# A change to a kernel

A Trainium2 kernel in raw Bass for eight cores. Each change is traced through the code before it is run; then its result is given, and at the end why.

## The reference

~~~python
import math
import jax, jax.numpy as jnp
from jax import lax
import numpy as np
D_MODEL = 2048
BATCH = 4
SEQ = 2048
DEPTH = 1
DA_HEADS = 8
DA_HEAD_DIM = 64
D_ATTN = DA_HEADS * 2 * DA_HEAD_DIM
ROPE_THETA = 500000.0
ROT_DIM = DA_HEAD_DIM // 4
Q_BLOCK = 128
D_CONV = 1024
CONV_WIDTH = 31
NORM_EPS = 1e-6
SUBLN_EPS = 1e-5
LN_EPS = 1e-5
SPLITS = (D_ATTN, D_ATTN, D_ATTN, D_ATTN, 2 * D_CONV, D_CONV, D_MODEL, D_MODEL)
D_IN = D_ATTN * 4 + 2 * D_CONV + D_CONV + 2 * D_MODEL
kernel_name = 'hybrid_diffattn_conformer_gated_merge'
def lambda_init_fn(layer):
    return 0.8 - 0.6 * math.exp(-0.3 * layer)
def rms_norm(x, w, eps):
    xf = x.astype(jnp.float32)
    y = xf * lax.rsqrt(jnp.mean(xf * xf, axis=-1, keepdims=True) + eps)
    return (y * w.astype(jnp.float32)).astype(x.dtype)
def layer_norm(x, g, b, eps):
    xf = x.astype(jnp.float32)
    mu = jnp.mean(xf, axis=-1, keepdims=True)
    xc = xf - mu
    var = jnp.mean(xc * xc, axis=-1, keepdims=True)
    y = xc * lax.rsqrt(var + eps) * g.astype(jnp.float32) + b.astype(jnp.float32)
    return y.astype(x.dtype)
def partial_rotary(x, positions):
    half = ROT_DIM // 2
    inv_freq = ROPE_THETA ** (-jnp.arange(0, ROT_DIM, 2, dtype=jnp.float32) / ROT_DIM)
    ang = positions.astype(jnp.float32)[:, None] * inv_freq[None, :]
    cos = jnp.cos(ang)[None, :, None, None, :]
    sin = jnp.sin(ang)[None, :, None, None, :]
    xf = x.astype(jnp.float32)
    x1 = xf[..., :half]
    x2 = xf[..., half:ROT_DIM]
    r1 = (x1 * cos - x2 * sin).astype(x.dtype)
    r2 = (x2 * cos + x1 * sin).astype(x.dtype)
    return jnp.concatenate([r1, r2, x[..., ROT_DIM:]], axis=-1)
def diff_attention(q, k, v, lam):
    B, S, H, _, d = q.shape
    nb = S // Q_BLOCK
    scale = d ** -0.5
    qb = q.reshape(B, nb, Q_BLOCK, H, 2, d).transpose(1, 0, 2, 3, 4, 5)
    kpos = jnp.arange(S)
    neg = jnp.finfo(jnp.float32).min
    def block(args):
        qblk, i = args
        s = jnp.einsum('bqhcd,bkhcd->bhcqk', qblk, k,
                       preferred_element_type=jnp.float32) * scale
        qpos = i * Q_BLOCK + jnp.arange(Q_BLOCK)
        mask = qpos[:, None] >= kpos[None, :]
        s = jnp.where(mask, s, neg)
        p = jax.nn.softmax(s, axis=-1)
        a = p[:, :, 0] - lam * p[:, :, 1]
        return jnp.einsum('bhqk,bkhe->bqhe', a.astype(v.dtype), v)
    o = lax.map(block, (qb, jnp.arange(nb)))
    return o.transpose(1, 0, 2, 3, 4).reshape(B, S, H, 2 * d)
def causal_depthwise_conv(u, w, b):
    c = u.shape[-1]
    y = lax.conv_general_dilated(
        u, w[:, None, :].astype(u.dtype), window_strides=(1,),
        padding=[(CONV_WIDTH - 1, 0)], dimension_numbers=('NWC', 'WIO', 'NWC'),
        feature_group_count=c)
    return y + b.astype(u.dtype)
def setup_inputs(seed: int = 0) -> dict:
    key = jax.random.key(seed)
    ks = jax.random.split(key, 20)
    f32 = jnp.float32
    L = DEPTH
    def nrm(k, shape, scale):
        return jax.random.normal(k, shape, f32) * scale
    return {
        'x': jax.random.normal(ks[0], (BATCH, SEQ, D_MODEL), f32),
        'norm_pre_w': 1.0 + nrm(ks[1], (L, D_MODEL), 0.01),
        'w_in': nrm(ks[2], (L, D_MODEL, D_IN), D_MODEL ** -0.5),
        'lambda_q1': nrm(ks[3], (L, DA_HEAD_DIM), 0.1),
        'lambda_k1': nrm(ks[4], (L, DA_HEAD_DIM), 0.1),
        'lambda_q2': nrm(ks[5], (L, DA_HEAD_DIM), 0.1),
        'lambda_k2': nrm(ks[6], (L, DA_HEAD_DIM), 0.1),
        'subln_w': 1.0 + nrm(ks[7], (L, 2 * DA_HEAD_DIM), 0.01),
        'w_o_attn': nrm(ks[8], (L, D_ATTN, D_MODEL), D_ATTN ** -0.5),
        'b_glu': nrm(ks[9], (L, 2 * D_CONV), 0.01),
        'w_dw': nrm(ks[10], (L, CONV_WIDTH, D_CONV), CONV_WIDTH ** -0.5),
        'b_dw': nrm(ks[11], (L, D_CONV), 0.01),
        'ln_g': 1.0 + nrm(ks[12], (L, D_CONV), 0.01),
        'ln_b': nrm(ks[13], (L, D_CONV), 0.01),
        'w_pw2': nrm(ks[14], (L, D_CONV, D_MODEL), D_CONV ** -0.5),
        'b_pw2': nrm(ks[15], (L, D_MODEL), 0.01),
        'w_out': nrm(ks[16], (L, D_MODEL, D_MODEL), D_MODEL ** -0.5),
        'norm_post_w': 1.0 + nrm(ks[17], (L, D_MODEL), 0.01),
    }
def reference(x, norm_pre_w, w_in, lambda_q1, lambda_k1, lambda_q2, lambda_k2, subln_w,
              w_o_attn, b_glu, w_dw, b_dw, ln_g, ln_b, w_pw2, b_pw2, w_out, norm_post_w):
    B, S, _ = x.shape
    positions = jnp.arange(S)
    split_points = [int(p) for p in np.cumsum(SPLITS)[:-1]]
    for l in range(DEPTH):
        h = rms_norm(x, norm_pre_w[l], NORM_EPS)
        proj = h @ w_in[l]
        q, k, v, z_a, u_glu, z_c, ga, gc = jnp.split(proj, split_points, axis=-1)
        q = partial_rotary(q.reshape(B, S, DA_HEADS, 2, DA_HEAD_DIM), positions)
        k = partial_rotary(k.reshape(B, S, DA_HEADS, 2, DA_HEAD_DIM), positions)
        v = v.reshape(B, S, DA_HEADS, 2 * DA_HEAD_DIM)
        lam_init = lambda_init_fn(l)
        lam = (jnp.exp(jnp.sum(lambda_q1[l].astype(jnp.float32) * lambda_k1[l].astype(jnp.float32)))
               - jnp.exp(jnp.sum(lambda_q2[l].astype(jnp.float32) * lambda_k2[l].astype(jnp.float32)))
               + lam_init)
        o = diff_attention(q, k, v, lam)
        o = rms_norm(o, subln_w[l], SUBLN_EPS) * (1.0 - lam_init)
        o = o.reshape(B, S, D_ATTN) * jax.nn.silu(z_a)
        y_attn = o @ w_o_attn[l]
        u = u_glu + b_glu[l]
        u = u[..., :D_CONV] * jax.nn.sigmoid(u[..., D_CONV:])
        u = causal_depthwise_conv(u, w_dw[l], b_dw[l])
        u = layer_norm(u, ln_g[l], ln_b[l], LN_EPS)
        u = jax.nn.silu(u) * jax.nn.silu(z_c)
        y_conv = u @ w_pw2[l] + b_pw2[l]
        m = jax.nn.sigmoid(ga) * y_attn + jax.nn.sigmoid(gc) * y_conv
        out = m @ w_out[l]
        x = x + rms_norm(out, norm_post_w[l], NORM_EPS)
    return x
~~~

## The kernel

This version passes the check below. Parts that the changes do not touch are left out, as marked.

~~~python
import math
from contextlib import ExitStack
import numpy as np
import ml_dtypes
import concourse.bass as bass
import concourse.mybir as mybir
from concourse.bass_utils import run_bass_kernel_spmd
F32 = mybir.dt.float32
BF16 = mybir.dt.bfloat16
I32 = mybir.dt.int32
AF = mybir.ActivationFunctionType
ALU = mybir.AluOpType
# ... lines 13 to 17 left out
C_Q, C_K, C_V, C_ZA, C_GLU, C_ZC, C_GA, C_GC = 0, 1024, 2048, 3072, 4096, 6144, 7168, 9216
# ... lines 19 to 23 left out
class Trk:
# ... lines 25 to 37 left out
    def _wait(self, e, key, val):
# ... lines 39 to 43 left out
        self.prog[e].append(('wait', key, val))
# ... lines 45 to 70 left out
    def op(self, e, fn, reads=(), writes=(), sig=True):
        self._deps(e, reads, writes)
        if sig:
            self.cnt[e] += 1
            tok = (e, self.cnt[e])
            if e == 'pe':
                self.pe_dirty = False
        else:
            tok = (e, self.cnt[e] + 1)
            if e == 'pe':
                self.pe_dirty = True
        self.prog[e].append(('op', fn, sig))
        self._record(tok, reads, writes)
        return tok
    def dma(self, e, out, in_, reads=(), writes=(), key=None):
        assert key is not None
# ... lines 87 to 89 left out
        self.dcnt[key] = self.dcnt.get(key, 0) + 16
        self.prog[e].append(('dma', (out, in_), key))
# ... lines 92 to 94 left out
    def handover(self, olds, news):
        best = {}
        for o in olds:
            tk = self.lastw.get(o)
            toks = list(self.readers.get(o, ()))
            if tk is not None:
                toks.append(tk)
            for k, v in toks:
                best[k] = max(best.get(k, 0), v)
        for n in news:
            merged = dict(best)
            for k, v in self.readers.get(n, ()):
                merged[k] = max(merged.get(k, 0), v)
            self.readers[n] = list(merged.items())
# ... lines 109 to 111 left out
    def check(self):
# ... lines 113 to 115 left out
        while progress:
            progress = False
            for e in self.ENG:
                p = self.prog[e]
                while ptr[e] < len(p):
                    it = p[ptr[e]]
                    if it[0] == 'wait':
                        if val.get(it[1], 0) < it[2]:
                            break
                    elif it[0] == 'op':
                        if it[2]:
                            val[e] = val.get(e, 0) + 1
                    else:
                        val[it[2]] = val.get(it[2], 0) + 16
# ... lines 130 to 147 left out
def emit(nc, half_d, progs):
    for t in progs:
        t.check()
    def run(e, eng):
        half = eng.value_load(half_d[0:1, 0:1])
        with eng.If(half < 1):
# ... lines 154 to 156 left out
    with nc.Block() as block:
        @block.tensor
        def _(eng):
            run('pe', eng)
        @block.scalar
        def _(eng):
            run('act', eng)
        @block.vector
        def _(eng):
            run('dve', eng)
        @block.gpsimd
        def _(eng):
            run('pool', eng)
        @block.sync
        def _(eng):
            run('sp', eng)
def panel_cols():
    def rng(c, n=256):
        return list(range(c, c + n))
    def dims(c, j):
        return [c + 64 * hc + 8 * jj + d for jj in (2 * j, 2 * j + 1) for hc in range(16) for d in range(8)]
# ... lines 178 to 191 stand in the diff
        self.half = half
        if half == 0:
            self.first, self.no, self.halo, self.nx = 0, 1152, 0, 0
            self.xg = ((0, 384), (384, 384), (768, 384))
            self.xtg = ()
            self.fg = ((0, 384), (384, 384), (768, 384))
            self.slots = ((0, 2), (2, 2), (4, 2), (6, 2), (8, 1))
            self.rate = 6
        else:
            self.first, self.no, self.halo, self.nx = 1152, 896, 32, 1152
# ... lines 202 to 213 left out
    def steps(self):
        out = []
        for si, (q0, nq) in enumerate(self.slots):
            t0 = self.first // 128 + q0
            lst = []
            if nq == 2:
                lst.append([(t0, 0, 256, 0, True), (t0 + 1, 128, 128, 256, True)])
                lst += [[(k, 0, 256, 0, False), (k + 1, 0, 256, 256, False)] for k in range(0, t0, 2)]
            else:
                r = t0 % 4
                ent = [(t0 - r + i, 0, 128, 128 * i, False) for i in range(r)] + [(t0, 0, 128, 128 * r, True)]
                lst.append(ent)
                lst += [[(k + i, 0, 128, 128 * i, False) for i in range(4)] for k in range(0, t0 - r, 4)]
            for n, ent in enumerate(lst):
                out.append((si, q0, nq, ent, n == 0, n == len(lst) - 1))
        return out
def build():
# ... lines 231 to 233 left out
    half_d = dram("half", [1, 1], I32)
# ... lines 235 to 249 left out
    with es:
        ps = es.enter_context(nc.psum_tensor("ps", [128, 4096], F32))[:, :]
# ... lines 252 to 254 left out
        for half in range(2):
            with ExitStack() as mem:
                t = Trk(nc, es, sem, dsem)
                program(nc, t, Half(half), io, ps, mem)
                progs.append(t)
        emit(nc, half_d, progs)
    return nc
class Bump:
    def __init__(self, base, at=0):
        self.base, self.at = base, at
    def bf(self, n):
        v = self.base[:, self.at // 2:self.at // 2 + n]
        self.at += 2 * n
        return v
# ... lines 269 to 275 left out
def program(nc, t, H, io, ps, mem):
    NO, NH, NU, NX, HALO, NT, NK = H.no, H.nh, H.nu, H.nx, H.halo, H.nt, H.nk
    XM, FM = max(n for _, n in H.xg), max(n for _, n in H.fg)
    NG = len(H.fg)
    KG = H.kg
    half = H.half
    def sb(name, cols, dt):
        return mem.enter_context(nc.sbuf_tensor("%s%d" % (name, half), [128, cols], dt))[:, :]
    hTo_a = sb("hTo", 16 * NH, BF16)
    hTx_a = sb("hTx", 16 * NX, BF16) if NX else None
    wring = sb("wring", 16384, BF16)
    zoz_a = sb("zoz", NT * 1024, BF16)
# ... lines 288 to 292 left out
    r1 = sb("r1", 48640 if half == 0 else 38336, BF16)
    hTo = hTo_a.rearrange("p (a n) -> p a n", a=16)
    hTx = hTx_a.rearrange("p (a n) -> p a n", a=16) if NX else None
    uT = uT_a.rearrange("p (c n) -> p c n", c=8)
    zoz = zoz_a.rearrange("p (i n) -> p i n", i=NT)
# ... lines 298 to 306 left out
    sublnw = cfs[:, CF_SUBLN:CF_SUBLN + 128]
# ... lines 308 to 312 left out
    rcol = small[:, 16:32]
# ... lines 314 to 322 left out
    def bank(b, n=512, off=0):
        return ps[:, 512 * b + off:512 * b + off + n]
# ... lines 325 to 328 left out
    Sx = m.f32(NX) if NX else None
    u4 = m.bf(4 * NU).rearrange("p (j n) -> p j n", j=4)
    xq_at = m.at
    wdg = [m.bf(1024).rearrange("p (k n) -> p k n", k=32) for k in range(2)]
# ... lines 333 to 336 left out
    m.at = max(m.at, mq.at)
# ... lines 338 to 341 left out
    zat = [mz.f32(512) for k in range(2)]
    assert mz.at <= m.at
    dg = [m.f32(128) for k in range(3)]
    Rx = m.f32(NX) if NX else None
# ... lines 346 to 351 left out
    assert mx.at <= m.at
    cw = m.f32(CW_N)
    w4v = cw[:, 0:256].rearrange("p (c k) -> p c k", c=8)
    lamv = cw[:, 256:512]
    m = Bump(r1)
    csb = m.f32(2 * FM)
    crs = m.f32(2 * FM)
    rp = [m.f32(2 * FM) for k in range(2)]
    kst = [m.bf(FM) for k in range(4)]
# ... lines 361 to 367 stand in the diff
    t0s = [m.f32(128) for k in range(2)]
    zt = [m.f32(FM) for k in range(2)]
    zs = m.f32(FM)
    m = Bump(r1)
    mT = m.bf(16 * NO).rearrange("p (a n) -> p a n", a=16)
    woutA = m.bf(16384).rearrange("p (a n) -> p a n", a=16)
    mo = Bump(zoz_a)
    sga, sgc, f1, f2 = (mo.f32(FM) for k in range(4))
    if NX:
        m2 = Bump(hTx_a)
        ozT = m2.bf(8 * NO).rearrange("p (h n) -> p h n", h=8)
        wopb = [m2.bf(4096).rearrange("p (w a n) -> p w a n", w=2, a=8) for k in range(2)]
    else:
        ozT = m.bf(8 * NO).rearrange("p (h n) -> p h n", h=8)
        wopb = [b.bf(4096).rearrange("p (w a n) -> p w a n", w=2, a=8) for b in (m, mo)]
    mi = Bump(zoz_a)
    xs.append(mi.f32(4 * XM))
# ... lines 385 to 387 left out
    xso = [mi.f32(4 * 280).rearrange("p (a n) -> p a n", a=4) for k in range(3)] if NX else []
    me = Bump(hTo_a)
    xr = [me.f32(D) for k in range(2)]
    ost = [me.f32(D), me.f32(D) if half == 0 else m.f32(D)]
    mu = Bump(uT_a)
    junkG = mu.bf(D)
    wvs = mu.f32(D)
    def load_panel(k, slot):
        dst = wring[:, 4096 * slot:4096 * (slot + 1)]
        for c in range(4):
            t.dma('pool', dst[:, 1024 * c:1024 * (c + 1)], io["wp"][k, :, 1024 * c:1024 * (c + 1)],
                  writes=[('W', slot, c)], key=('Wk', slot, c))
    loaded = set()
    def load_upto(k):
        for n in range(k + 1):
            if n < P_F and n not in loaded:
                loaded.add(n)
                load_panel(n, n % 4)
    def panel(k):
        load_upto(LAST.get(k, k + 3))
        slot = k % 4
        return (wring[:, 4096 * slot:4096 * (slot + 1)].rearrange("p (a n) -> p a n", a=16),
                [('W', slot, c) for c in range(4)])
# ... lines 411 to 416 left out
    def lam_setup():
        for k in range(2):
            lv = lamv[:, 128 * k:128 * k + 64]
            t.op('dve', lambda e, k=k, lv=lv: e.tensor_tensor(out=lv, in0=lv, in1=lamv[:, 128 * k + 64:128 * k + 128], op=ALU.mult),
# ... lines 421 to 426 left out
    def rsqrt_ops(out, src, n, scale, eps, rd, wr):
        v, ti, a, b = nt_v[:, 0:n], nt_i[:, 0:n], nt_a[:, 0:n], nt_b[:, 0:n]
        f = [lambda: t.op('dve', lambda e: e.tensor_scalar(out=v, in0=src, scalar1=scale, scalar2=eps, op0=ALU.mult, op1=ALU.add),
                          reads=rd + ['small'], writes=['nt_v']),
             lambda: t.op('dve', lambda e: e.tensor_scalar(out=ti.bitcast(I32), in0=v.bitcast(I32), scalar1=1, scalar2=None,
                                                           op0=ALU.logical_shift_right), reads=['nt_v', 'small'], writes=['nt_i']),
             lambda: t.op('dve', lambda e: e.tensor_scalar(out=b, in0=v, scalar1=-0.5, scalar2=None, op0=ALU.mult),
                          reads=['nt_v', 'small'], writes=['nt_b']),
             lambda: t.op('dve', lambda e: e.tensor_scalar(out=out.bitcast(I32), in0=ti.bitcast(I32), scalar1=-1.0, scalar2=float(0x5f3759df),
                                                           op0=ALU.mult, op1=ALU.add), reads=['nt_i', 'small'], writes=wr)]
        step = [lambda: t.op('dve', lambda e: e.tensor_tensor(out=a, in0=out, in1=out, op=ALU.mult), reads=wr + ['small'], writes=['nt_a']),
                lambda: t.op('dve', lambda e: e.tensor_tensor(out=a, in0=a, in1=b, op=ALU.mult), reads=['nt_a', 'nt_b'], writes=['nt_a']),
                lambda: t.op('dve', lambda e: e.scalar_tensor_tensor(out=out, in0=a, scalar=1.5, in1=out, op0=ALU.add, op1=ALU.mult),
# ... lines 440 to 445 left out
        at = (base + c) * D + 512 * n * q
# ... lines 447 to 455 left out
    def x_half(xv, nm, q, n, dst, hn):
        if q % 2 == 0:
            t.op('dve', lambda e: e.tensor_tensor(out=dst, in0=xv, in1=wpre[:, 4 * q:4 * q + 4].unsqueeze(2).to_broadcast([128, 4, n]), op=ALU.mult),
                 reads=[nm, 'cf'], writes=[hn])
        else:
            for a in range(4):
                t.op('act', lambda e, a=a: e.activation(out=dst[:, a, :], in_=xv[:, a, :], func=AF.Copy, scale=wpre[:, 4 * q + a:4 * q + a + 1]),
                     reads=[nm, 'cf'], writes=[hn])
    def x_sum(xv, nm, q, sv, sn):
# ... lines 465 to 500 left out
        for i, sv in enumerate(srcs):
# ... lines 502 to 537 left out
    def glu_mm(cc, g):
        w, rw = panel(P_GLU + cc)
# ... lines 540 to 542 left out
        for x in (1, 0):
            for dc in range(16):
                t.op('pe', lambda e, dc=dc, x=x: e.matmul(
                    bank(2 * par + x, n), lhsT=w[:, dc, 128 * x:128 * x + 128], rhs=hTo[:, dc, c:c + n],
                    start=(dc == 0), stop=(dc == 15)), reads=[rw[dc // 4], ('hTo', g, dc // 4)], writes=[('ps', 2 * par + x)], sig=(dc == 15))
    def glu_ev(cc, g):
# ... lines 549 to 553 left out
        t.op('dve', lambda e: e.tensor_tensor(out=tgv, in0=bank(2 * par + 1, n), in1=Rg, op=ALU.mult),
# ... lines 555 to 557 left out
        t.op('dve', lambda e: e.tensor_tensor(out=tav, in0=bank(2 * par, n), in1=Rg, op=ALU.mult),
             reads=[('ps', 2 * par), ('R1', g)], writes=[('ta', par)])
        t.op('dve', lambda e: e.scalar_tensor_tensor(out=uT[:, cc, u0:u0 + n], in0=tav, scalar=bglu[:, cc:cc + 1],
                                                     in1=tgv, op0=ALU.add, op1=ALU.mult),
# ... lines 562 to 570 left out
    def wd_build(cc):
        t.op('dve', lambda e: e.tensor_tensor(
            out=wdg[cc % 2], in0=p32.unsqueeze(1).to_broadcast([128, 32, 32]),
            in1=w4v[:, cc, :].unsqueeze(2).to_broadcast([128, 32, 32]), op=ALU.mult),
            reads=['cb', 'cw'], writes=[('wdg', cc % 2)])
    ccnt = [0]
    def conv(cc):
        rd = [('wdg', cc % 2)] + [('u4', i) for i in range(4)]
        for th, (c, n) in enumerate(H.fg):
            b = 4 + ccnt[0] % 2
            ccnt[0] += 1
            for q in range(8):
                for j in range(4):
                    t.op('pe', lambda e, q=q, j=j, c=c, n=n, b=b: e.matmul(
                        ps[32 * j:32 * j + 32, 512 * b:512 * b + n], lhsT=wdg[cc % 2][:, j * 8 + q, :],
                        rhs=u4[:, j, c + 1 + 4 * q:c + 1 + 4 * q + n], start=(q == 0), stop=(q == 7)),
                        reads=rd, writes=[('ps', b)], sig=(q == 7 and j == 3))
            hc = slice(c, c + n)
            yv = ysq[:, 0:n]
            t.op('act', lambda e, b=b, hc=hc, n=n: e.activation(out=yT[:, cc, hc], in_=bank(b, n), func=AF.Identity, bias=bdw[:, cc:cc + 1]),
# ... lines 591 to 602 left out
    all_s1 = [('s1', g) for g in range(NG)]
    all_s2 = [('s2', g) for g in range(NG)]
    def stats():
        for k, sv, nm in ((0, s1, 's1'), (1, s2, 's2')):
            for th, (c, n) in enumerate(H.fg):
                b = 2 + NG * k + th
                t.op('pe', lambda e, b=b, sv=sv, c=c, n=n: e.matmul(bank(b, n), lhsT=onesf, rhs=sv[:, c:c + n], start=True, stop=True),
                     reads=['onesf', (nm, th)], writes=[('ps', b)])
        def banks(b):
            return ps[:, 512 * b:512 * (b + NG)].rearrange("p (g n) -> p g n", g=NG)[:, :, 0:FM]
        def grp(v):
            return v.rearrange("p (g n) -> p g n", g=NG)
        t.op('act', lambda e: e.activation(out=grp(s1), in_=banks(2), func=AF.Copy), reads=[('ps', 2 + k) for k in range(NG)], writes=all_s1)
        t.op('dve', lambda e: e.tensor_tensor(out=s2, in0=s1, in1=s1, op=ALU.mult), reads=all_s1, writes=all_s2)
        t.op('dve', lambda e: e.tensor_tensor(out=grp(s2), in0=banks(2 + NG), in1=grp(s2), op=ALU.subtract),
             reads=[('ps', 2 + NG + k) for k in range(NG)] + all_s2, writes=all_s2)
# ... lines 619 to 621 left out
    def ln_epi(cc):
        yn = [('yT', cc, g) for g in range(NG)]
        t.op('dve', lambda e: e.tensor_tensor(out=yT[:, cc, :], in0=yT[:, cc, :], in1=s1, op=ALU.subtract), reads=yn + all_s1, writes=yn)
        t.op('dve', lambda e: e.tensor_tensor(out=yT[:, cc, :], in0=yT[:, cc, :], in1=s2, op=ALU.mult), reads=yn + all_s2, writes=yn)
        t.op('act', lambda e: e.activation(out=uT[:, cc, 32:NU], in_=yT[:, cc, :], func=AF.Silu, scale=lng[:, cc:cc + 1], bias=lnb[:, cc:cc + 1]),
             reads=yn + ['cf'], writes=[('uT', cc, g) for g in range(3)] + [('u2T', cc, g) for g in range(NG)])
    class Banks:
        def __init__(self, ids):
            self.ids, self.n = ids, 0
        def take(self):
            self.n += 1
            return self.ids[(self.n - 1) % len(self.ids)]
    def tok_tile(kt):
        if kt < NX // 128:
# ... lines 636 to 674 stand in the diff
    kcnt = [0]
    def moving(g):
        c, n, t0, own = KG[g]
        if own:
            return (lambda dc: hTo[:, dc, c:c + n]), own_res, R1[:, c:c + n], own_r
        return (lambda dc: hTx[:, dc, c:c + n]), oth_res, Rx[:, c:c + n], [('Rx', c // 384)]
    def chunk_mm(pk, ci, g, b):
        w, rw = panel(pk)
        get, rd, _, _ = moving(g)
        n = KG[g][1]
        for dc in range(16):
            t.op('pe', lambda e, dc=dc: e.matmul(bank(b, n), lhsT=w[:, dc, 128 * ci:128 * ci + 128], rhs=get(dc), start=(dc == 0), stop=(dc == 15)),
                 reads=[rw[dc // 4]] + rd, writes=[('ps', b)], sig=(dc == 15))
    def chunk_out(isq, j, g, fill):
# ... lines 689 to 691 left out
        at = t0 - H.first if isq else t0
        fill(kst[k][:, 0:n], ('kst', k))
        t.dma('sp', (qsw if isq else ksw)[j][:, :, at:at + n], kst[k][:, 0:n], reads=[('kst', k)],
              writes=[('qs' if isq else 'ks', j, g)], key=('kst', k))
    def kq_plain(pk, isq, jp, ci, g, banks):
        b = banks.take()
        chunk_mm(pk, ci, g, b)
        _, _, rv, rn = moving(g)
        n = KG[g][1]
        chunk_out(isq, 2 * jp + ci, g, lambda o, nm: t.op(
            'dve', lambda e: e.tensor_tensor(out=o, in0=bank(b, n), in1=rv, op=ALU.mult), reads=[('ps', b)] + rn, writes=[nm]))
# ... lines 703 to 707 left out
    def cs_scale(g):
        n = KG[g][1]
        _, _, rv, rn = moving(g)
        t.op('dve', lambda e: e.tensor_tensor(out=pair2(crs, n), in0=pair2(csb, n), in1=rv.unsqueeze(1).to_broadcast([128, 2, n]), op=ALU.mult),
             reads=['csb'] + rn, writes=['crs'])
    def kq_rope(pk, isq, g, banks):
        n = KG[g][1]
        bs = [banks.take(), banks.take()]
        for ci in range(2):
            chunk_mm(pk, ci, g, bs[ci])
        r = [pair2(rp[ci], n) for ci in range(2)]
        for ci in range(2):
            t.op('dve', lambda e, ci=ci: e.tensor_tensor(out=r[ci], in0=bank(bs[ci], n).unsqueeze(1).to_broadcast([128, 2, n]), in1=pair2(crs, n), op=ALU.mult),
                 reads=[('ps', bs[ci]), 'crs'], writes=[('rp', ci)])
        rd = [('rp', 0), ('rp', 1)]
        chunk_out(isq, 0, g, lambda o, nm: t.op('dve', lambda e: e.tensor_tensor(out=o, in0=r[0][:, 0, :], in1=r[1][:, 1, :], op=ALU.subtract),
                                                reads=rd, writes=[nm]))
        chunk_out(isq, 1, g, lambda o, nm: t.op('dve', lambda e: e.tensor_tensor(out=o, in0=r[1][:, 0, :], in1=r[0][:, 1, :], op=ALU.add),
                                                reads=rd, writes=[nm]))
    def load_head(h):
# ... lines 728 to 748 stand in the diff
        h, si, q0, nq, ent, first, last = pairs[n]
        hp = h % 2
        pb = 2 * (n % 2)
        et = ET[n % 3]
        rd = [('KT', hp), ('QT', hp)]
        for k, (kt, qo, qn, o, masked) in enumerate(ent):
            for c in range(2):
                t.op('pe', lambda e, kt=kt, qo=qo, qn=qn, o=o, c=c: e.matmul(
                    bank(pb + c, qn, o), lhsT=KT[hp][64 * c:64 * c + 64, 128 * kt:128 * kt + 128],
                    rhs=QT[hp][64 * c:64 * c + 64, 128 * q0 + qo:128 * q0 + qo + qn], start=True, stop=True),
                    reads=rd, writes=[('ps', pb + c)], sig=(k == len(ent) - 1 and c == 1))
        w = sum(x[2] for x in ent)
        src = ps[:, 512 * pb:512 * pb + 1024].rearrange("p (c n) -> p c n", c=2)[:, :, 0:w]
        t.op('act', lambda e: e.activation(out=et[:, :, 0:w], in_=src, func=AF.Exp, scale=0.125),
             reads=[('ps', pb), ('ps', pb + 1)], writes=[('ET', n % 3)])
        for kt, qo, qn, o, masked in ent:
            if masked:
                v = et[:, :, o:o + 128]
                t.op('dve', lambda e, v=v: e.tensor_tensor(out=v, in0=v, in1=tri.unsqueeze(1).to_broadcast([128, 2, 128]), op=ALU.mult),
# ... lines 768 to 774 stand in the diff
            begin = first and sub not in [y[1] for y in todo[:i]]
            final = last and sub not in [y[1] for y in todo[i + 1:]]
            for c in range(2):
                t.op('pe', lambda e, kt=kt, sub=sub, o=o, c=c, begin=begin, final=final: e.matmul(
                    bank(4 + sub, 129, 256 * c), lhsT=et[:, c, o:o + 128], rhs=VA[slot][:, kt, hl, 0:129],
                    start=(begin and c == 0), stop=(final and c == 1)),
                    reads=[('ET', n % 3), ('VA', slot, kt), ('Vone', slot)], writes=[('ps', 4 + sub)],
                    sig=c == 1 and (i == len(todo) - 1 or final))
        if last:
# ... lines 784 to 786 left out
    def run_late(n):
        for _ in range(min(n, len(late))):
            late.pop(0)[1]()
    def finalize(h, si, q0, nq):
# ... lines 791 to 798 left out
        f = [lambda: t.op('dve', lambda e: e.reciprocal(out=rs, in_=ac[:, :, :, 128]), reads=[an, 'small'], writes=[('rs', fk)]),
             lambda: t.op('dve', lambda e: e.tensor_scalar(out=rs[:, :, 1], in0=rs[:, :, 1], scalar1=neglam, scalar2=None, op0=ALU.mult),
                          reads=[('rs', fk), 'neglam'], writes=[('rs', fk)])]
        for sub in range(nq):
# ... lines 803 to 805 left out
            f += [lambda sub=sub: t.op('dve', lambda e: e.tensor_scalar(out=t0s[sub], in0=ac[:, sub, 0, 0:128], scalar1=rs[:, sub, 0:1],
                                                                        scalar2=None, op0=ALU.mult),
                                       reads=[an, ('rs', fk)], writes=[('t0s', sub)]),
                  lambda sub=sub, oi=oi, on=on: t.op('dve', lambda e: e.scalar_tensor_tensor(
                      out=oi, in0=ac[:, sub, 1, 0:128], scalar=rs[:, sub, 1:2], in1=t0s[sub], op0=ALU.mult, op1=ALU.add),
                      reads=[an, ('rs', fk), ('t0s', sub)], writes=[on]),
                  lambda sub=sub, oi=oi, on=on, i=i: t.op('dve', lambda e: e.scalar_tensor_tensor(
                      out=t0s[sub], in0=oi, scalar=1.0, in1=oi, op0=ALU.mult, op1=ALU.mult, accum_out=ssqh[:, h, i:i + 1]),
                      reads=[on, 'small'], writes=[('t0s', sub), ('ssqh', h, i)])]
        late.extend((fk, x) for x in f)
        if si == NS - 1:
            f = rsqrt_ops(rstdh[:, h, 0:NT], ssqh[:, h, 0:NT], NT, 1.0 / 128, 1e-5, [('ssqh', h, i) for i in range(NT)], [('rstdh', h)])
            def scaled(i):
                v = zoz[:, i, 128 * h:128 * h + 128]
                t.op('dve', lambda e: e.scalar_tensor_tensor(out=v, in0=ob[:, i, :], scalar=rstdh[:, h, i:i + 1], in1=v,
                                                             op0=ALU.mult, op1=ALU.mult),
                     reads=[('osb', h % 2, i), ('rstdh', h), ('oz', i, h)], writes=[('oz', i, h)])
# ... lines 823 to 839 left out
    def oz_turns(h, banks):
        def turn(i0, i1):
            assert h in oz_done
            b = banks.take()
            n = 128 * (i1 - i0)
            for i in range(i0, i1):
                t.op('pe', lambda e, i=i: e.transpose(out=bank_bf(b)[:, 128 * (i - i0):128 * (i - i0) + 128], in_=zoz[:, i, 128 * h:128 * h + 128],
                                                      identity=ident),
                     reads=[('oz', i, h), 'cb'], writes=[('ps', b)], sig=(i == i1 - 1))
            o = ozT[:, h, 128 * i0:128 * i1]
            if h % 2:
                t.op('act', lambda e: e.activation(out=o, in_=bank_bf(b)[:, 0:n], func=AF.Copy), reads=[('ps', b)], writes=[('ozT', h, i0)])
            else:
                t.op('dve', lambda e: e.tensor_copy(out=o, in_=bank_bf(b)[:, 0:n]), reads=[('ps', b)], writes=[('ozT', h, i0)])
        return [lambda i0=i0: turn(i0, min(i0 + 5, NT)) for i0 in range(0, NT, 5)]
    ozT_all = [('ozT', h, i0) for h in range(8) for i0 in range(0, NT, 5)]
    def zc_pieces(cc, g, banks):
        box = {}
        c0, n = H.fg[g]
        def pc(c):
            if c == 0:
                box['b'] = banks.take()
                box['w'], box['rw'] = panel(P_ZC[cc // 2])
            b, w = box['b'], box['w']
            get, rd, rv, rn = moving(g)
            for dc in range(4 * c, 4 * c + 4):
                t.op('pe', lambda e, dc=dc: e.matmul(bank(b, n), lhsT=w[:, dc, 128 * (cc % 2):128 * (cc % 2) + 128], rhs=get(dc),
                                                     start=(dc == 0), stop=(dc == 15)),
                     reads=[box['rw'][dc // 4]] + rd, writes=[('ps', b)], sig=(dc == 15))
            if c == 3:
                p = g % 2
                uv = uT[:, cc, 32 + c0:32 + c0 + n]
                zv, sv = zt[p][:, 0:n], zs[:, 0:n]
                t.op('dve', lambda e: e.tensor_tensor(out=zv, in0=bank(b, n), in1=rv, op=ALU.mult), reads=[('ps', b)] + rn, writes=[('zt', p)])
                t.op('act', lambda e: e.activation(out=sv, in_=zv, func=AF.Tanh, scale=0.5), reads=[('zt', p)], writes=['zs'])
                t.op('dve', lambda e: e.scalar_tensor_tensor(out=zv, in0=sv, scalar=1.0, in1=zv, op0=ALU.add, op1=ALU.mult),
                     reads=[('zt', p), 'zs'], writes=[('zt', p)])
                t.op('dve', lambda e: e.tensor_tensor(out=uv, in0=uv, in1=zv, op=ALU.mult),
                     reads=[('zt', p), ('u2T', cc, g)], writes=[('u2T', cc, g)])
        return [lambda c=c: pc(c) for c in range(4)]
# ... lines 880 to 891 left out
    load_upto(0)
    wait_for('sp', [('W', 0, 1)])
# ... lines 894 to 896 left out
    load_upto(2)
    for i in range(4):
        own_run(i)
    wait_for('sp', [('W', 2, 1)])
# ... lines 901 to 913 left out
    if NX:
# ... lines 915 to 934 left out
    t.handover([('xs', k) for k in range(7)], all_s1 + all_s2 + [('yT', cc, g) for cc in range(8) for g in range(NG)])
# ... lines 936 to 946 left out
    if NX:
# ... lines 948 to 967 left out
    for n, (cc, g) in enumerate((cc, g) for cc in range(3, 8) for g in range(3)):
# ... lines 969 to 972 left out
        for _ in range(2 if n in (2, 5, 8) else 1):
            if NX and nx[0] <= NP:
                oth_run()
    assert nx[0] == (17 if NX else 0)
    t.op('dve', lambda e: e.tensor_scalar(out=sublnw, in0=sublnw, scalar1=1.0 - LAM_INIT, scalar2=None, op0=ALU.mult),
         reads=['cf'], writes=['sublnw'])
    t.op('dve', lambda e: e.tensor_scalar(out=bpw2x, in0=bpw2, scalar1=2.0, scalar2=None, op0=ALU.mult),
         reads=['cf'], writes=['bpw2x'])
    if NX:
        oth_sums()
# ... lines 983 to 996 stand in the diff
        + [('dgx', k) for k in range(9)] + ['ysq', ('ta', 0), ('ta', 1), ('tg', 0), ('tg', 1), ('zat', 0), ('zat', 1), ('dg', 0), ('dg', 1), ('dg', 2)]
    lnbuf = all_s1 + all_s2 + [('yT', cc, g) for cc in range(8) for g in range(NG)]
    kqbuf = ['csb', 'crs', ('rp', 0), ('rp', 1)] + [('kst', k) for k in range(4)]
    t.handover(phase1, kqbuf)
    cs_load(0)
    stats()
    kb = Banks(list(range(8)))
    for g in range(len(KG)):
        cs_scale(g)
        if g + 1 < len(KG):
            cs_load(g + 1)
        kq_rope(P_K0, False, g, kb)
        if g == 0:
            stats_end()
        if g < NG:
            kq_rope(P_Q0, True, g, kb)
    plain = [(False, jp, ci, g) for jp in range(1, 4) for ci in range(2) for g in range(len(KG))] \
        + [(True, jp, ci, g) for jp in range(1, 4) for ci in range(2) for g in range(NG)]
    for n, (isq, jp, ci, g) in enumerate(plain):
        kq_plain((P_Q if isq else P_K) + jp - 1, isq, jp, ci, g, kb)
        if n % 4 == 1 and n // 4 < 8:
            ln_epi(n // 4)
    attbuf = [('KT', 0), ('KT', 1), ('QT', 0), ('QT', 1), ('Vone', 0), ('Vone', 1)] + [('VA', k, u) for k in range(2) for u in range(NK)] \
        + [('ET', k) for k in range(3)] + [('osb', p, i) for p in range(2) for i in range(NT)] + [('accs', 0), ('accs', 1)] \
        + [('t0s', 0), ('t0s', 1), ('zt', 0), ('zt', 1), 'zs']
    t.handover(phase1 + lnbuf + kqbuf + [('Rx', k) for k in range(3)], attbuf)
    load_head(0)
    load_head(1)
# ... lines 1025 to 1056 stand in the diff
        for w in weights:
            assert next(att) == w
            got += w
            upto = min(len(fill), int(round(len(fill) * got / total)))
            while done < upto:
                fill[done]()
                done += 1
        assert done == len(fill)
    for _ in att:
        raise AssertionError
# ... lines 1067 to 1073 left out
    def woutB_load(q4):
        t.dma('pool', wring[:, 4096 * q4:4096 * (q4 + 1)], io["wout"][4 + q4],
              writes=[('W', q4, c) for c in range(4)], key=('woutB', q4))
# ... lines 1077 to 1081 left out
    t.handover(attbuf, [('mT', n, g) for n in range(16) for g in range(NG)] + [('woutA', q) for q in range(4)] + [('ost', 1, 0), ('ost', 1, 1)])
    def f_begin():
        tb = Banks([6, 7, 4, 5])
        for h in (6, 7):
            for f in oz_turns(h, tb):
                f()
        t.handover([('oz', i, h) for i in range(NT) for h in range(8)], ['sga', 'sgc', 'f1', 'f2'] + ([] if NX else [('wop', 1)]))
        wop_load(1)
    it = 0
    for pi in range(8):
        sa, sc = (2 * pi) % 4, (2 * pi + 1) % 4
        wga = wring[:, 4096 * sa:4096 * (sa + 1)].rearrange("p (a n) -> p a n", a=16)
        wgc = wring[:, 4096 * sc:4096 * (sc + 1)].rearrange("p (a n) -> p a n", a=16)
        wsl = wopb[pi % 2]
        for ci in range(2):
            nch = pi * 2 + ci
            cs = slice(128 * ci, 128 * ci + 128)
            for tg, (c0, n) in enumerate(H.fg):
                b0 = 4 * (it % 2)
                it += 1
                o = [bank(b0 + k, n) for k in range(4)]
                for k, w, slot in ((0, wga, sa), (1, wgc, sc)):
                    for dc in range(16):
                        t.op('pe', lambda e, dc=dc, k=k, w=w, o=o, cs=cs, c0=c0, n=n: e.matmul(
                            o[k], lhsT=w[:, dc, cs], rhs=hTo[:, dc, HALO + c0:HALO + c0 + n], start=(dc == 0), stop=(dc == 15)),
                            reads=[('W', slot, dc // 4)] + own_res, writes=[('ps', b0 + k)], sig=(dc == 15))
                for fc in range(8):
                    t.op('pe', lambda e, fc=fc, o=o, wsl=wsl, cs=cs, c0=c0, n=n: e.matmul(
                        o[3], lhsT=wsl[:, 1, fc, cs], rhs=uT[:, fc, 32 + c0:32 + c0 + n], start=(fc == 0), stop=(fc == 7)),
                        reads=[('wop', pi % 2)] + [('u2T', c, tg) for c in range(8)], writes=[('ps', b0 + 3)], sig=(fc == 7))
                if it == 1:
                    f_begin()
                for fc in range(8):
                    t.op('pe', lambda e, fc=fc, o=o, wsl=wsl, cs=cs, c0=c0, n=n: e.matmul(
                        o[2], lhsT=wsl[:, 0, fc, cs], rhs=ozT[:, fc, c0:c0 + n], start=(fc == 0), stop=(fc == 7)),
                        reads=[('wop', pi % 2)] + ozT_all, writes=[('ps', b0 + 2)], sig=(fc == 7))
                Rg = R1[:, HALO + c0:HALO + c0 + n]
                for k, sg, nm in ((0, sga[:, 0:n], 'sga'), (1, sgc[:, 0:n], 'sgc')):
                    t.op('dve', lambda e, k=k, sg=sg, o=o, Rg=Rg: e.tensor_tensor(out=sg, in0=o[k], in1=Rg, op=ALU.mult),
# ... lines 1121 to 1123 left out
                t.op('dve', lambda e, o=o, f1v=f1v, sgav=sgav: e.tensor_tensor(out=f1v, in0=o[2], in1=sgav, op=ALU.mult),
                     reads=[('ps', b0 + 2), 'sga'], writes=['f1'])
                t.op('dve', lambda e, o=o, f2v=f2v, sgcv=sgcv, nch=nch: e.scalar_tensor_tensor(out=f2v, in0=o[3], scalar=bpw2x[:, nch:nch + 1], in1=sgcv,
                                                                                             op0=ALU.add, op1=ALU.mult),
                     reads=[('ps', b0 + 3), 'sgc', 'bpw2x'], writes=['f2'])
                t.op('dve', lambda e, nch=nch, c0=c0, n=n, f1v=f1v, f2v=f2v: e.scalar_tensor_tensor(
                    out=mT[:, nch, c0:c0 + n], in0=f2v, scalar=0.5, in1=f1v, op0=ALU.mult, op1=ALU.add),
# ... lines 1131 to 1143 left out
    woutB = wring.rearrange("p (a n) -> p a n", a=16)
    t.handover(own_res, [('xr', 0), ('xr', 1)] + [('ost', p, hh) for p in range(2 if half == 0 else 1) for hh in range(2)])
    t.handover([('u2T', c, g) for c in range(8) for g in range(NG)] + [('uT', c, g) for c in range(8) for g in range(3)], ['junkG', 'wvs'])
    def g_mm(i, npn):
        b = 4 * (i % 2) + npn
        c0 = (npn % 2) * 512
        mres = [('mT', tg) for tg, (c, n) in enumerate(H.fg) if c < 128 * i + 128 and c + n > 128 * i]
        for dc in range(16):
            wsrc = woutA if npn < 2 else woutB
            wres = [('woutA', dc // 4)] if npn < 2 else [('W', dc // 4, c) for c in range(4)]
            t.op('pe', lambda e, dc=dc, wsrc=wsrc: e.matmul(
                bank(b), lhsT=mT[:, dc, i * 128:(i + 1) * 128], rhs=wsrc[:, dc, c0:c0 + 512], start=(dc == 0), stop=(dc == 15)),
# ... lines 1156 to 1228 left out
def make_in_maps(inputs):
# ... lines 1230 to 1243 left out
    for core in range(8):
        b = core // 2
        H = Half(core % 2)
# ... lines 1247 to 1259 left out
def kernel(**inputs):
# ... lines 1261 to 1264 left out
    for core in range(8):
        H = Half(core % 2)
        out[core // 2, H.first:H.first + H.no] = np.asarray(res.results[core]["out"], np.float32)[0:H.no]
    return out
~~~

## The check

Each version is built for the chip and then run in the instruction-level simulator with its race detector on. The run must end, and the outputs must be finite and agree with the reference within bounds. A version can fail by a data race, a semaphore race, a deadlock, NaN or inf, wrong values, a read of memory that it has not written, or a refusal by the build. The simulator fills memory that was never written with NaN and refuses most reads of bytes that still belong to an earlier tile. The race detector takes semaphore waits and drains, with what follows from them, as order. Queue order serves between TensorE's matmuls and transposes, except in the row-tile case below; on another engine it does not order a compute instruction's write after an earlier compute instruction's read, whatever the distance. It also counts as data races, when nothing orders them, two engines on one PSUM bank and 32-partition quadrant, reads included; two matmuls from different row tiles of one tiling mode into one bank and quadrant; and two Pool instructions in which different Q7 cores both read or both write the same 16 partitions, the cores being counted from each operand's start partition. A wait on an engine's compute instruction covers its earlier compute instructions. Most reads of SBUF or PSUM bytes last written under another tensor's name are refused, padding included.

## Change 1, to the kernel above

~~~diff
--- before.py
+++ after.py
@@ -178,14 +178,14 @@
     p = [rng(C_GLU + 128 * c, 128) + rng(C_GLU + 1024 + 128 * c, 128) for c in range(8)]
     p += [rng(C_ZA + 256 * g) for g in range(4)]
     p += [dims(C_K, 0), dims(C_Q, 0)] + [dims(C_K, j) for j in range(1, 4)] + [dims(C_Q, j) for j in range(1, 4)]
-    p += [rng(C_V), rng(C_V + 256), rng(C_ZC), rng(C_V + 512), rng(C_V + 768), rng(C_ZC + 256), rng(C_ZC + 512), rng(C_ZC + 768)]
+    p += [rng(C_V + 256 * g) for g in range(4)] + [rng(C_ZC + 256 * g) for g in range(4)]
     for k in range(8):
         p += [rng(C_GA + 256 * k), rng(C_GC + 256 * k)]
     return p
 P_GLU, P_ZA, P_K0, P_Q0, P_K, P_Q, P_F = 0, 8, 12, 13, 14, 17, 28
-P_V = (20, 21, 23, 24)
-P_ZC = (22, 25, 26, 27)
-LAST = {0: 2, 1: 2, 2: 3, 12: 15, 13: 15}
+P_V = (20, 22)
+P_ZC = (24, 25, 26, 27)
+LAST = {0: 2, 1: 2, 2: 3, 12: 15, 13: 15, 8: 11, 10: 13, 20: 23, 22: 25}
 ND = 144
 class Half:
     def __init__(self, half):
@@ -361,7 +361,7 @@
     m = Bump(r1)
     KT = [m.bf(128 * NK) for k in range(2)]
     QT = [m.bf(NO) for k in range(2)]
-    VA = [m.bf(NK * 260).rearrange("p (m h e) -> p m h e", m=NK, h=2) for k in range(2)]
+    VA = [m.bf(NK * 520).rearrange("p (m h e) -> p m h e", m=NK, h=4) for k in range(2)]
     ET = [m.bf(1024).rearrange("p (c n) -> p c n", c=2) for k in range(3)]
     osb = [m.f32(128 * NT).rearrange("p (i n) -> p i n", i=NT) for k in range(2)]
     accs = [m.f32(520)[:, 0:516].rearrange("p (b c n) -> p b c n", b=2, c=2) for k in range(2)]
@@ -636,39 +636,38 @@
             return (lambda dc: hTx[:, dc, 128 * kt:128 * kt + 128]), oth_res
         c = HALO + 128 * kt - NX
         return (lambda dc: hTo[:, dc, c:c + 128]), own_res
-    def proj_chunks(pk, tiles, box, banks, evac):
+    def panel2(k):
+        load_upto(LAST[k])
+        slot = k % 4
+        v = wring[:, 4096 * slot:4096 * (slot + 2)].rearrange("p (s a n) -> p a s n", s=2, a=16)
+        return v, [[('W', slot, c), ('W', slot + 1, c)] for c in range(4)]
+    def proj_chunks(pk, kt, banks, evac):
+        box = {}
         def pc(c):
             if c == 0:
                 box['b'] = banks.take()
-                box['w'], box['rw'] = panel(pk)
+                box['w'], box['rw'] = panel2(pk)
             b, w = box['b'], box['w']
-            x = c // 2
-            get, rd = tok_tile(tiles[x])
-            for dc in range(8 * (c % 2), 8 * (c % 2) + 8):
-                t.op('pe', lambda e, dc=dc: e.matmul(bank(b, 256, 256 * x), lhsT=get(dc), rhs=w[:, dc, :], start=(dc == 0), stop=(dc == 15)),
-                     reads=[box['rw'][dc // 4]] + rd, writes=[('ps', b)], sig=(dc == 15 and x == len(tiles) - 1))
-            if c == 2 * len(tiles) - 1:
+            get, rd = tok_tile(kt)
+            for dc in range(4 * c, 4 * c + 4):
+                t.op('pe', lambda e, dc=dc: e.matmul(bank(b).rearrange("p (s n) -> p s n", s=2), lhsT=get(dc), rhs=w[:, dc, :, :],
+                                                     start=(dc == 0), stop=(dc == 15)),
+                     reads=box['rw'][dc // 4] + rd, writes=[('ps', b)], sig=(dc == 15))
+            if c == 3:
                 evac(b)
-        return [lambda c=c: pc(c) for c in range(2 * len(tiles))]
-    def units(n0, n1):
-        return [list(range(k, min(k + 2, n1))) for k in range(n0, n1, 2)]
+        return [lambda c=c: pc(c) for c in range(4)]
     zcnt = [0]
-    def za_unit(g, tiles, banks):
+    def za_unit(g, kt, banks):
         def evac(b):
             p = zcnt[0] % 2
             zcnt[0] += 1
-            k = len(tiles)
-            i0 = tiles[0] - NX // 128
-            for x in range(k):
-                t.op('act', lambda e, x=x: e.activation(out=zat[p][:, 256 * x:256 * x + 256], in_=bank(b, 256, 256 * x), func=AF.Silu,
-                                                        scale=rcol[:, tiles[x]:tiles[x] + 1]),
-                     reads=[('ps', b), 'rcolo'], writes=[('zat', p)])
+            i = kt - NX // 128
+            t.op('act', lambda e: e.activation(out=zat[p], in_=bank(b), func=AF.Silu, scale=rcol[:, kt:kt + 1]), reads=[('ps', b), 'rcolo'], writes=[('zat', p)])
             t.op('dve', lambda e: e.tensor_tensor(
-                out=zoz[:, i0:i0 + k, 256 * g:256 * g + 256].rearrange("p i (h n) -> p i h n", h=2),
-                in0=zat[p][:, 0:256 * k].rearrange("p (i h n) -> p i h n", i=k, h=2),
-                in1=sublnw.unsqueeze(1).unsqueeze(1).to_broadcast([128, k, 2, 128]), op=ALU.mult),
-                reads=[('zat', p), 'sublnw'], writes=[('oz', i0 + i, 2 * g + h) for i in range(k) for h in range(2)])
-        for f in proj_chunks(P_ZA + g, tiles, {}, banks, evac):
+                out=zoz[:, i, 512 * g:512 * g + 512].rearrange("p (h n) -> p h n", h=4), in0=zat[p].rearrange("p (h n) -> p h n", h=4),
+                in1=sublnw.unsqueeze(1).to_broadcast([128, 4, 128]), op=ALU.mult),
+                reads=[('zat', p), 'sublnw'], writes=[('oz', i, 4 * g + h) for h in range(4)])
+        for f in proj_chunks(P_ZA + 2 * g, kt, banks, evac):
             f()
     ksw = io["ks"].rearrange("h (c j d) n -> j (h c) d n", c=2, j=8, d=8)
     qsw = io["qs"].rearrange("h (c j d) n -> j (h c) d n", c=2, j=8, d=8)
@@ -728,21 +727,18 @@
         t.dma('sp', KT[h % 2], io["ks"][h, :, 0:128 * NK], reads=[('ks', j, g) for j in range(8) for g in range(len(KG))], writes=[('KT', h % 2)], key=('KT', h % 2))
         t.dma('sp', QT[h % 2], io["qs"][h, :, 0:NO], reads=[('qs', j, g) for j in range(8) for g in range(NG)], writes=[('QT', h % 2)], key=('QT', h % 2))
     vcnt = [0]
-    def v_unit(g, tiles, banks):
-        slot = g % 2
+    def v_unit(g, kt, banks):
         def evac(b):
             vcnt[0] += 1
-            for x, kt in enumerate(tiles):
-                sv = bank(b, 256, 256 * x).rearrange("p (h e) -> p h e", h=2)
-                dv = VA[slot][:, kt, :, 0:128]
-                rc = rcol[:, kt:kt + 1]
-                if vcnt[0] % 2:
-                    t.op('act', lambda e, sv=sv, dv=dv, rc=rc: e.activation(out=dv, in_=sv, func=AF.Copy, scale=rc),
-                         reads=[('ps', b), 'rcolo', 'rcolx'], writes=[('VA', slot, kt)])
-                else:
-                    t.op('dve', lambda e, sv=sv, dv=dv, rc=rc: e.tensor_scalar(out=dv, in0=sv, scalar1=rc, scalar2=None, op0=ALU.mult),
-                         reads=[('ps', b), 'rcolo', 'rcolx'], writes=[('VA', slot, kt)])
-        return proj_chunks(P_V[g], tiles, {}, banks, evac)
+            sv = bank(b).rearrange("p (h e) -> p h e", h=4)
+            dv = VA[g][:, kt, :, 0:128]
+            rc = rcol[:, kt:kt + 1]
+            if vcnt[0] % 2:
+                t.op('act', lambda e: e.activation(out=dv, in_=sv, func=AF.Copy, scale=rc), reads=[('ps', b), 'rcolo', 'rcolx'], writes=[('VA', g, kt)])
+            else:
+                t.op('dve', lambda e: e.tensor_scalar(out=dv, in0=sv, scalar1=rc, scalar2=None, op0=ALU.mult),
+                     reads=[('ps', b), 'rcolo', 'rcolx'], writes=[('VA', g, kt)])
+        return proj_chunks(P_V[g], kt, banks, evac)
     pairs = [(h,) + st for h in range(8) for st in H.steps()]
     NS = len(H.slots)
     def emit_qk(n):
@@ -768,7 +764,7 @@
                      reads=['cb', ('ET', n % 3)], writes=[('ET', n % 3)])
     def emit_pv(n):
         h, si, q0, nq, ent, first, last = pairs[n]
-        slot, hl = (h // 2) % 2, h % 2
+        slot, hl = h // 4, h % 4
         et = ET[n % 3]
         todo = [(kt, (qo + 128 * x) // 128, o + 128 * x) for kt, qo, qn, o, masked in ent for x in range(qn // 128)]
         for i, (kt, sub, o) in enumerate(todo):
@@ -983,14 +979,13 @@
     t.handover([('xso', k) for k in range(3)] + [('xs', 7)], [('oz', i, h) for i in range(NT) for h in range(8)])
     t.handover([('ta', 0), ('ta', 1), ('tg', 0), ('tg', 1)], [('zat', 0), ('zat', 1)])
     zb = Banks([0, 1, 2, 3])
-    own_units = units(NX // 128, NK)
-    zu = [(g, u) for g in range(4) for u in own_units]
+    zu = [(g, u) for g in range(2) for u in range(NX // 128, NK)]
     for n, (g, u) in enumerate(zu):
-        if n in (3, 8, 13):
+        if n in (2, 6, 10):
             next_conv()
-        if NX and n == 14:
+        if NX and n == 12:
             oth_factors()
-        if NX and n == 15:
+        if NX and n == 13:
             oth_spread()
         za_unit(g, u, zb)
     phase1 = [('So', k) for k in range(3)] + [('Sx', k) for k in range(5)] + [('u4', i) for i in range(4)] + [('wdg', 0), ('wdg', 1)] \
@@ -1025,32 +1020,29 @@
     lam_setup()
     for k in range(2):
         t.op('dve', lambda e, k=k: e.memset(VA[k][:, :, :, 128:130], 1.0), writes=[('Vone', k)])
-    for u in units(0, NK):
-        for f in v_unit(0, u, kb):
+    for kt in range(NK):
+        for f in v_unit(0, kt, kb):
             f()
     att = att_stream()
     fb = Banks([6, 7])
     per = len(pairs) // 4
     for g in range(4):
         fill = []
-        zcu = [(cc, k) for cc in ((0,), (1,), (2,), (3, 4, 5, 6, 7))[g] for k in range(NG)]
-        if g == 1:
-            for cc, k in zcu:
-                fill += zc_pieces(cc, k, fb)
-        if g < 3:
-            for u in units(0, NK):
-                fill += v_unit(g + 1, u, fb)
-        else:
+        chunks = ((), (0, 1), (2, 3), (4, 5, 6, 7))[g] if half == 0 else ((), (), (0, 1, 2), (3, 4, 5, 6, 7))[g]
+        zcu = [(cc, k) for cc in chunks for k in range(NG)]
+        tiles = (range(NK), (), (), ()) if half == 0 else (range(8), range(8, 16), (), ())
+        for kt in tiles[g]:
+            fill += v_unit(1, kt, fb)
+        if g == 3:
             t.handover(oth_res + lnbuf + ['cw', ('lj', 0), ('lj', 1)], ozT_all + [('wop', 0)] + ([('wop', 1)] if NX else []))
-        if g != 1:
-            turns = [f for h in range(6) for f in oz_turns(h, fb)]
-            for n, (cc, k) in enumerate(zcu):
-                fill += zc_pieces(cc, k, fb)
-                if g == 3 and n >= 2:
-                    left = len(zcu) - n
-                    for _ in range(-(-len(turns) // left)):
-                        fill.append(turns.pop(0))
-            assert g < 3 or not turns
+        turns = [f for h in range(6) for f in oz_turns(h, fb)]
+        for n, (cc, k) in enumerate(zcu):
+            fill += zc_pieces(cc, k, fb)
+            if g == 3 and n >= 2:
+                left = len(zcu) - n
+                for _ in range(-(-len(turns) // left)):
+                    fill.append(turns.pop(0))
+        assert g < 3 or not turns
         weights = [1.0 for pr in pairs[per * g:per * g + per] for y in range(2 if pr[6] else 1)]
         total = sum(weights[:-3])
         done, got = 0, 0.0
~~~

### Trace

1. Hunks in order.
   - `panel_cols` puts the four V panels at 20..23 and the four ZC panels at 24..27. `P_V`, `P_ZC` and `LAST` follow.
   - `VA` goes from two heads per slot (260 columns per tile) to four (520).
   - `proj_chunks` now takes two neighbouring `wring` slots through `panel2`, one token tile and a full 512-column bank. `units` goes.
   - `za_unit` handles four heads of one tile in `zat`, `zoz` and `rcol`.
   - `v_unit` writes `VA[g]`, with g 0 or 1.
   - `emit_pv` uses `h // 4` and `h % 4`.
   - The za loop gets new trip numbers, and the attention fill gets new V and ZC schedules.

2. Panel order. The list gives GLU 0..7, ZA 8..11, K0 12, Q0 13, K 14..16, Q 17..19, V 20..23, ZC 24..27. `P_K = 14`, `P_Q = 17`, `P_V = (20, 22)` and `P_ZC = (24, ...)` agree with it.

3. Does `panel2` run past the ring? Its callers pass 8, 10, 20 and 22, so the slots are 0, 2, 0, 2. The largest range is `8192:16384`, inside the 16384 columns. The split `(s a n)` with s=2, a=16 leaves n=256, the same layout that `panel` reads. Operand `w[:, dc, :, :]` is [128, 2, 256] with an s step of 4096, and 512 columns is the moving limit. The out view is [128, 2, 256] fp32, which is 2048 bytes. The Trainium skill's PSUM page allows one matmul output up to one 2 KiB bank, so the operand and the bank are legal.

4. Can a load overwrite a panel still in use? Ring walk:
   - `panel2(8)` loads up to 11. Slot 3 held GLU panel 7, whose matmuls are emitted before the za loop.
   - `panel2(10)` comes after every g=0 unit and loads 12 and 13 into slots 0 and 1, whose panels 8 and 9 are finished.
   - `panel(12)` loads 14 and 15 into slots 2 and 3 after the last za unit.
   - `panel(14)` loads 16 and 17 into slots 0 and 1 after K0 and Q0. Panels 15..19 then load 18..22, each into the slot of the panel just finished.
   - `panel2(20)` loads 23 into slot 3 after panel 19.
   - `panel2(22)` loads 24 and 25 into slots 0 and 1. All V g=0 units are emitted in the loop before `att_stream`.
   - `panel(24)` takes the default k+3 = 27 and puts 26 and 27 into slots 2 and 3, which held V panels 22 and 23.

   The last load matters most. Half 0 emits all nine V g=1 tiles in group 0, and ZC starts in group 1. Half 1 emits tiles 0..7 and 8..15 in groups 0 and 1, and ZC starts in group 2. `assert done == len(fill)` empties each group, so the readers are recorded before the load is traced.

5. Read lists: `box['rw'][dc // 4] + rd` names the chunk in both slots, for example `('W', 2, c)` and `('W', 3, c)`. Chunk c holds 1024 columns, four `a` rows of 256, which matches `dc // 4`. Every chunk loaded is therefore waited for by a TensorE read before its key is used again, so no DMA semaphore has two loads in flight.

6. Deadlock on the Pool queue? Each load waits only on work emitted earlier, such as the TensorE work that step 4 lists, and no load of an older panel stands behind a newer one. No cycle appears.

7. Accumulation: four pieces of four `dc` fill one bank, with `start` at dc=0 and `stop` at dc=15. Attention matmuls interleave between pieces, but they use banks 0..5 and the fill uses 6 and 7. The bits cleared by a first matmul are per bank, so the V sum is not cleared midway. An unsignalled piece gets the token of the next TensorE signal. The TensorE page says matmuls complete in program order, so that signal covers it.

8. `za_unit`: `zat[p]` is f32(512), equal to the bank. Output `zoz[:, i, 512g:512g+512]` as [128, 4, 128] meets `in0` and the broadcast `sublnw` in shape. With g 0 and 1, `4 * g + h` names heads 0..7 and all 1024 columns are written. `i = kt - NX // 128` runs 0..6 in half 1 and 0..8 in half 0.

9. Are the conv and other-half factor hooks still reached? Half 1 has 2 x 7 = 14 units, n = 0..13, so 2, 6, 10, 12 and 13 all occur. Half 0 has 18. Three `next_conv` calls remain, as before. Inner lines of `oth_factors` are left out, but za banks 0..3 stay tracked by `('ps', b)`.

10. Space in `r1`, in bf16 columns.
    - Half 0: KT 2304, QT 2304, VA 9360, ET 3072, osb 4608, accs 2080, t0s 512, zt and zs 2304, total 26544 of 48640.
    - Half 1: KT 4096, QT 1792, VA 16640, ET 3072, osb 3584, accs 2080, t0s 512, and three FM buffers of at most 512 floats, 3072, total at most 34848 of 38336.

    Both fit by more than 5 KiB.

11. Does the longer attention area reach bytes that its handover does not name? The handover covers `phase1 + lnbuf + kqbuf` and `Rx`. `cw`, with `lamv` inside, is not in it, and `lam_setup` reads `lamv` afterwards. `cw` is the last allocation of the phase-1 bump. The half-1 end of 38336 exceeds the later layout's 14336 + 16384 + 4096 = 34816, which suggests phase 1 sets it. With 512 floats `cw` would start near 37312, above 34848. `CW_N` and the bump's first lines are left out, so this is inferred. In half 0 ozT begins at 34816, above 26544.

12. `VA` contents: a 520 row split by h=4 gives 130 per head. Values go to 0:128, and the memset writes 128:130 on both slots for every head. `emit_pv` reads `0:129` at `h % 4`, all written. Heads 0..3 use slot 0, filled before attention. Heads 4..7 begin in group 2, and slot 1 is complete by group 0 or 1. No slot is refilled.

13. ZC and turns: half 0 covers chunks 0,1 / 2,3 / 4..7, half 1 covers 0..2 / 3..7, so all eight once. In half 0 group 3 there are 12 units and 12 turns. At n=2, left=10 takes 2, and at left=1 the rest go, so `assert g < 3 or not turns` holds. The first turn now comes at 12/60 of the fill against 12/72 before, later than the heads it needs. The `oth_res` handover at g=3 follows the last V read of `hTx`, in group 1.

14. Forecast: no fault is found. The riskiest new access is the load of ZC panels 26 and 27 into slots 2 and 3. It is closed by the `tiles` and `chunks` tables, which finish V before any ZC, with `assert done == len(fill)`. The remaining doubt is the unseen placement of `cw`. A pass is expected.

Verdict before the run: it passes the check (chance of passing: 88 in 100).

### Result

The version passed the check. It also gave the right result on a Trainium2 chip.

## Why change 1 passed

A near version gave wrong values:

~~~text
output 0 (4, 2048, 2048): relative error 1.832e-01 (under 2e-2 is asked for); farthest at (3, 1005, 348): -1.8152258396148682 for 1.339179277420044
~~~

From that version to this one:

~~~diff
--- before.py
+++ after.py
@@ -1029,9 +1029,9 @@
     for g in range(4):
         fill = []
-        chunks = ((0, 1), (), (2, 3), (4, 5, 6, 7))[g] if half == 0 else ((), (), (0, 1, 2), (3, 4, 5, 6, 7))[g]
+        chunks = ((), (0, 1), (2, 3), (4, 5, 6, 7))[g] if half == 0 else ((), (), (0, 1, 2), (3, 4, 5, 6, 7))[g]
         zcu = [(cc, k) for cc in chunks for k in range(NG)]
-        if g < 2:
-            for kt in range(NK // 2 * g, NK if g else NK // 2):
-                fill += v_unit(1, kt, fb)
+        tiles = (range(NK), (), (), ()) if half == 0 else (range(8), range(8, 16), (), ())
+        for kt in tiles[g]:
+            fill += v_unit(1, kt, fb)
         if g == 3:
             t.handover(oth_res + lnbuf + ['cw', ('lj', 0), ('lj', 1)], ozT_all + [('wop', 0)] + ([('wop', 1)] if NX else []))
~~~

The place most easily broken is the life of V panels 22 and 23 in `wring` slots 2 and 3. The first ZC piece calls `panel(P_ZC[cc // 2])`, that is `panel(24)`, whose default `load_upto(LAST.get(k, k + 3))` loads panels 26 and 27 into slots 2 and 3. Nothing brings 22 and 23 back: `panel2(22)` calls `load_upto(25)`, and `loaded` already holds them. This rule comes from the code.

The passing version therefore ends V before any ZC: `tiles = (range(NK), (), (), ()) if half == 0`, with half 0's chunks starting in group 1.

In the near version half 0 had chunks `(0, 1)` in group 0, after V tiles 0..3 of 9; tiles 4..8 followed in group 1. Those five tiles multiplied by ZC weights. The loads were tracked and ordered, so no race arose, only finite wrong V for heads 4..7. Half 1's order is the same in both versions.

The message fits: token 1005 is below 1152, hence half 0, and lies in tile 7, one of the five. The message names no panel, so the link rests on the differing lines.

The trace in hindsight. The forecast was right. Step 4 decided it, naming `panel(24)` loading 26 and 27 over V panels 22 and 23; step 14 ranked that load first and cited the `tiles` and `chunks` tables, the very lines the near version lacks. Recounted: 26544 and 34848 columns, 14 and 18 za units, 12/60 and 12/72 all hold.

Step 11 rested on left-out lines: the start of `cw` near 37312 assumes 512 floats, since `CW_N` is not printed. The pass shows no harm there but does not confirm that address. Step 9 also left `oth_factors` unseen; the result settles that doubt for the check.

To carry over. When consumers of a prefetched weight ring are rescheduled, find which later panel's prefetch reuses each slot, and check for each core variant that every reader of the old panel is emitted before that call; dependency tracking orders a misplaced reader but gives it the wrong weights.
